# A change to a kernel

A Trainium2 kernel in raw Bass. Each change is traced through the code before it is run; then its result is given, and at the end why.

## The inputs

From the reference program:

~~~python
D_MODEL = 2048
BATCH = 1
SEQ = 512
DEPTH = 1
A_HEADS = 8
A_HEAD_DIM = 64
A_V_DIM = 2 * A_HEAD_DIM
A_WIDTH = A_HEADS * A_V_DIM
B_HEADS = 8
B_Q_LORA = 512
B_KV_LORA = 512
B_NOPE = 128
B_ROPE = 64
B_V_DIM = 128
B_WIDTH = B_HEADS * B_V_DIM
N_BRANCH = 2
ROPE_THETA = 10000.0
NORM_EPS = 1e-6
SUBLN_EPS = 1e-5
Q_BLOCK = 128
A_Q_COLS = A_HEADS * 2 * A_HEAD_DIM
A_K_COLS = A_HEADS * 2 * A_HEAD_DIM
A_V_COLS = A_WIDTH
A_G_COLS = A_WIDTH
B_CQ_COLS = B_Q_LORA
B_CKV_COLS = B_KV_LORA
B_KR_COLS = B_ROPE
B_G_COLS = B_WIDTH
MERGE_COLS = N_BRANCH * D_MODEL
_SIZES = [A_Q_COLS, A_K_COLS, A_V_COLS, A_G_COLS, B_CQ_COLS, B_CKV_COLS, B_KR_COLS, B_G_COLS, MERGE_COLS]
IN_COLS = sum(_SIZES)
SPLIT_POINTS = [int(v) for v in np.cumsum(_SIZES)[:-1]]
kernel_name = "hybrid_diffattn_mla_gated_encoder"
_drawn_inputs = setup_inputs
def setup_inputs(seed: int = 0) -> dict:
    key = jax.random.key(seed)
    ks = jax.random.split(key, 20)
    f32 = jnp.float32
    nrm = lambda k, shape, fan_in: jax.random.normal(k, shape, f32) * (fan_in ** -0.5)
    gain = lambda k, shape: 1.0 + 0.02 * jax.random.normal(k, shape, f32)
    x = jax.random.normal(ks[0], (BATCH, SEQ, D_MODEL), f32)
    offsets = jax.random.randint(ks[1], (BATCH, 1), 0, 1024, dtype=jnp.int32)
    positions = (jnp.arange(SEQ, dtype=jnp.int32)[None, :] + offsets).astype(jnp.int32)
    return {
        "x": x,
        "positions": positions,
        "norm_g": gain(ks[2], (DEPTH, D_MODEL)),
        "w_in": nrm(ks[3], (DEPTH, D_MODEL, IN_COLS), D_MODEL),
        "lam_q1": 0.1 * jax.random.normal(ks[4], (DEPTH, A_HEAD_DIM), f32),
        "lam_k1": 0.1 * jax.random.normal(ks[5], (DEPTH, A_HEAD_DIM), f32),
        "lam_q2": 0.1 * jax.random.normal(ks[6], (DEPTH, A_HEAD_DIM), f32),
        "lam_k2": 0.1 * jax.random.normal(ks[7], (DEPTH, A_HEAD_DIM), f32),
        "a_subln_g": gain(ks[8], (DEPTH, A_V_DIM)),
        "w_oa": nrm(ks[9], (DEPTH, A_WIDTH, D_MODEL), A_WIDTH),
        "q_norm_g": gain(ks[10], (DEPTH, B_Q_LORA)),
        "w_uq": nrm(ks[11], (DEPTH, B_Q_LORA, B_HEADS * (B_NOPE + B_ROPE)), B_Q_LORA),
        "kv_norm_g": gain(ks[12], (DEPTH, B_KV_LORA)),
        "w_ukv": nrm(ks[13], (DEPTH, B_KV_LORA, B_HEADS * (B_NOPE + B_V_DIM)), B_KV_LORA),
        "w_ob": nrm(ks[14], (DEPTH, B_WIDTH, D_MODEL), B_WIDTH),
        "w_out": nrm(ks[15], (DEPTH, D_MODEL, D_MODEL), D_MODEL),
        "final_g": gain(ks[16], (D_MODEL,)),
    }
def setup_inputs(seed=0):
    import zlib
    import numpy as np
    out = dict(_drawn_inputs(seed))
    spreads = {}
    factors = {'norm_g': 5.261,
     'lam_k1': 6.959,
     'lam_q2': 7.335,
     'lam_k2': 2.81,
     'a_subln_g': 8.0,
     'q_norm_g': 8.0,
     'kv_norm_g': 8.0,
     'final_g': 2.904}
    for name, (base, spread) in spreads.items():
        noise = np.random.default_rng([zlib.crc32(name.encode()), seed]).standard_normal(out[name].shape)
        drawn = base * np.exp(spread * noise) if base else spread * noise
        out[name] = __import__('jax').numpy.asarray(drawn.astype(out[name].dtype))
    for name, factor in factors.items():
        out[name] = (out[name] * factor).astype(out[name].dtype)
    return out
~~~

## The kernel

This version passes the check below. Parts that the changes do not touch are left out, as marked.

~~~python
import math
from collections import namedtuple
from contextlib import ExitStack
import concourse.bass as bass
from concourse import mybir
F32 = mybir.dt.float32
F32R = mybir.dt.float32r
I32 = mybir.dt.int32
ALU = mybir.AluOpType
ACT = mybir.ActivationFunctionType
AX_X = mybir.AxisListType.X
P = 128
SEQ, D_MODEL = 512, 2048
TOK = SEQ // P
KT = D_MODEL // P
HEADS = 8
A_DIM, B_NOPE, B_ROPE = 64, 128, 64
LORA = 512
LT = LORA // P
# ... lines 20 to 27 left out
AHEAD = 2
A_STEPS, C_STEPS, B_STEPS = 6, 8, 4
A_READS = 3
A_READ0 = HEADS * A_READS
C0 = HEADS * A_STEPS
KR_STEP, VB_STEP = 2, 4
# ... lines 34 to 38 left out
B0 = C0 + C_STEPS
Y0 = B0 + B_STEPS * HEADS - 2
Y_UNITS = [(0, 0), (1, 0), (0, 1), (1, 1), (2, 0), (2, 1), (3, 0), (3, 1)]
U_STEPS = 4
Y_STEPS = U_STEPS * len(Y_UNITS)
Y_END = Y0 + Y_STEPS
TURN_AT = {13: (0, 1), 14: (2, 3), 17: (4, 5), 18: (6, 7), 25: (8, 9), 26: (10, 11)}
# ... lines 46 to 51 stand in the diff
OWN_RAW = 4
V_SPLIT = 4
PASSES = [("V0", 0, range(V_SPLIT)), ("V", 0, range(V_SPLIT, HALF_K)), ("V1", 0, range(V_SPLIT))]
PASSES += [(kind, g, range(HALF_K)) for g in range(M_GROUPS) for kind in ("X", "Y")]
L_STEPS = KT // 4
OUT_PASSES = [("C", OUT_G, range(L_STEPS)), ("X", OUT_G, range(HALF_K)), ("Y", OUT_G, range(HALF_K)),
# ... lines 58 to 62 left out
        self.hi = n % M_HI
# ... lines 64 to 123 left out
X_PARTS = [(0, slice(0, D_MODEL // 2)), (0, slice(D_MODEL // 2, D_MODEL)), (1, slice(0, D_MODEL // 2)),
# ... lines 125 to 127 left out
HALF_PIECE = SEQ
class Piece:
    def __init__(self, first, loop=0, stride=0):
        self.first = first
        self.slot = first % SLOTS
        self.n = loop * stride + first
        self.turn = loop * (stride // SLOTS) + first // SLOTS
    def after(self, k):
        return self.n + (k + 1)
Place = namedtuple("Place", "hi lo a21 a22 s12_raw s12_lo s12_hi s34_raw s34_lo s34_hi duos turn")
class Head:
    def __init__(self, h, base, loop=0):
        self.h, self.base, self.loop = h, base, loop
        self.own = (base // A_STEPS) % 2
    def piece(self, s):
        return Piece(self.base + s, self.loop, 2 * A_STEPS)
def pair_of_heads(i):
    return Head(i * 2 + 2, 2 * A_STEPS, i), Head(i * 2 + 3, 3 * A_STEPS, i)
def hybrid_encoder(nc, x, positions, norm_g, w_in, lam_q1, lam_k1, lam_q2, lam_k2, a_subln_g, w_oa,
                   q_norm_g, w_uq, kv_norm_g, w_ukv, w_ob, w_out, final_g, consts, out):
# ... lines 148 to 162 stand in the diff
        square_junk = at("square_junk", 96, [P, D_MODEL])
        s12_raw = at("s12_raw", 96, [P, HALF_K, 2, HALF_T])
        s12_lo = at("s12_lo", 96, [P, HALF_K, 2, HALF_T], F32R)
        s12_hi = at("s12_hi", 112, [P, HALF_K, 2, HALF_T], F32R)
        x_tok_in = at("x_tok_in", 128, [P, TOK, D_MODEL])
        s34_hi = at("s34_hi", 128, [P, HALF_K, 2, HALF_T], F32R)
        post_p1 = at("post_p1", 144, [P, 2 * SEQ])
# ... lines 170 to 178 stand in the diff
        dist = at("dist", 88, [P, TOK, SEQ])
# ... lines 180 to 187 stand in the diff
        merged = at("merged", 32, [P, 2, TOK, SEQ])
        sig = at("sig", 48, [P, 2, TOK, SEQ])
        mg_lo = at("mg_lo", 64, [P, KT, SEQ], F32R)
        mg_hi = at("mg_hi", 128, [P, KT, SEQ], F32R)
# ... lines 192 to 195 left out
        o_spare = at("o_spare", 128, [P, KT, SEQ])
        o_spare2 = at("o_spare2", 64, [P, KT, SEQ])
# ... lines 198 to 237 left out
        sin_t = at("sin_t", 196, [P, SEQ])
        kr_hi = at("kr_hi", 198, [P, SEQ], F32R)
        kr_lo = at("kr_lo", 200, [P, SEQ], F32R)
        qr_hl = at("qr_hl", 202, [P, SEQ], F32R)
        v_raw = at("v_raw", 202, [P, TOK, P])
        ones_sq = at("ones_sq", 204, [P, P], F32R)
        cst = at("cst", 204.5, [P, P + 2])
        small = at("small", 205.03125, [P, 160])
# ... lines 246 to 252 stand in the diff
        g_q, g_kv = small[:, 16:20], small[:, 20:24]
        g_sub = small[:, 24:25]
        lam = small[:, 25:26]
        ones = small[:, 26:27]
        mhalf = small[:, 27:31]
        pos_q = small[:, 31:35]
        x_ss, x_var, x_rstd = small[:, 35:39], small[:, 39:43], small[:, 43:47]
        mx, nm = small[:, 47:55], small[:, 55:63]
        sums, rs = small[:, 63:71], small[:, 71:79]
# ... lines 262 to 286 left out
        TR = bank[6]
        OB = bank[7]
        landed = [sem(f"landed{i}") for i in range(SLOTS)]
        hi_ready = sem("hi_ready")
        lo_ready = sem("lo_ready")
        used = sem("used")
# ... lines 293 to 307 left out
        v_full, v_kept, v_in = sem("v_full"), sem("v_kept"), sem("v_in")
# ... lines 309 to 311 left out
        s12_hi_ready, s12_lo_ready, s34_hi_ready, s34_lo_ready = (
            sem("s12_hi_ready"), sem("s12_lo_ready"), sem("s34_hi_ready"), sem("s34_lo_ready"))
# ... lines 314 to 340 left out
        c_squared, c_var_ready, c_rstd_ready, c_scaled, c_turned, c_hi_ready, c_lo_ready = (
            sem("c_squared"), sem("c_var_ready"), sem("c_rstd_ready"), sem("c_scaled"), sem("c_turned"),
            sem("c_hi_ready"), sem("c_lo_ready"))
        c_in = [sem(f"c_in{i}") for i in range(2)]
        rope_up = sem("rope_up")
# ... lines 346 to 359 left out
        LOW, HIGH = slice(0, 64), slice(64, P)
        BH = HEADS
        def b_banks(pair):
            return (ACC[1], ACC[0]) if pair[1] == LOW else (ACC[0], ACC[1])
# ... lines 364 to 390 left out
        def _(sp):
            def load(piece, parts):
                if not isinstance(piece.n, int) or piece.n >= SLOTS:
                    sp.wait_ge(used, piece.n - (SLOTS - 1))
                    sp.nop(nofuse=True)
                for dst, src in parts:
                    sp.dma_start(dst, src).then_inc(landed[piece.slot], 16)
# ... lines 398 to 417 left out
            def up_pieces(h, odd):
                piece = Piece(B0, h, B_STEPS)
                width = B_NOPE + B_ROPE
# ... lines 421 to 450 left out
            def merge_piece(n):
# ... lines 452 to 454 left out
                if st.kind in ("C", "L"):
# ... lines 456 to 458 left out
                    for dst, src in parts:
                        sp.dma_start(dst, src).then_inc(m_in[st.raw], 16)
# ... lines 461 to 473 left out
                for dst, src in parts:
                    sp.dma_start(dst, src).then_inc(m_in[st.raw], 16)
# ... lines 476 to 488 left out
            def residual(dst, cols, done):
                sp.dma_start(dst[:, :, :], x[0, :, cols].rearrange("(t p) c -> p t c", p=P)).then_inc(done, 16)
# ... lines 491 to 506 left out
            sp.dma_start(cst[:, :], consts[:, :]).then_inc(cst_in, 16)
            for i, (t, cols) in enumerate(X_PARTS):
# ... lines 509 to 514 left out
                sp.dma_start(x_tok_in[:, X_HOME[t], cols], x[0, t * P:(t + 1) * P, cols]).then_inc(x_in[i], 16)
            merge_piece(OWN_RAW - 1)
            with nc.allow_non_contiguous_dma("gains by partition"):
                for dst, src in ((g_q, q_norm_g), (g_kv, kv_norm_g), (g_sub_raw, a_subln_g)):
                    sp.dma_start(dst, src[0, :].rearrange("(t p) -> p t", p=P)).then_inc(gains_in, 16)
# ... lines 520 to 523 left out
            sp.dma_start(h_raw[:, 0:HALF_K, HALF_T:SEQ], a21_d.rearrange("p (k c) -> p k c", c=HALF_T)).then_inc(a21_moved, 16)
# ... lines 525 to 529 left out
            for i, src in enumerate((lam_q1, lam_k1, lam_q2, lam_k2)):
                sp.dma_start(lam_in[:, i, :], src.broadcast_to([P, A_DIM])).then_inc(lambdas_in, 16)
# ... lines 532 to 536 left out
            def compressed_in(j):
                cols = slice((1 - j) * LORA, (2 - j) * LORA)
                sp.dma_start(c_tok[:, j, :, :], c_d[:, cols].rearrange("(t p) c -> p t c", p=P)).then_inc(c_in[j], 16)
# ... lines 540 to 582 left out
            for t in range(TOK):
                for n, part_name, cols in FINAL_STORES:
                    sp.wait_ge(scaled_v, t * 2 + n)
                    part_of = {"last": last_x, "start": start}[part_name]
                    sp.dma_start(out[0, t * P:(t + 1) * P, cols], part_of[:, t, :]).then_inc(stored, 16)
            sp.wait_ge(stored, 16 * TOK * (len(FINAL_STORES) + 1))
        @block.gpsimd
        def _(pool):
# ... lines 591 to 594 left out
            pool.memset(ones_sq[:, :].bitcast(F32), 1.0).then_inc(ones_set, 1)
            pool.wait_ge(ones_set, 5)
            def rsqrt(dst, src, ready, n, done):
                pool.wait_ge(ready, n)
                pool.tensor_tensor(dst, src, mhalf[:, 0:src.shape[1]], ALU.pow).then_inc(done, 1)
# ... lines 600 to 607 left out
            pool.memset(ka_lo[LOW, 1, :].bitcast(F32), 0.0).then_inc(zeros_set, 1)
# ... lines 609 to 618 left out
                for t in range(3):
                    halve(h, t)
            for t in range(TOK):
# ... lines 622 to 631 stand in the diff
                    act.wait_ge(use_sem, n_use)
                act.activation(dst, src, ACT.Copy).then_inc(proj_hi, 1)
            def pt_hi(head, t, src):
# ... lines 635 to 637 left out
                act.activation(pt[:, 0, :, (t % 2) * P:(t % 2 + 1) * P],
                               src[:, :].rearrange("p (k c) -> p k c", k=TOK), ACT.Copy).then_inc(pt_hi_ready, 1)
# ... lines 640 to 652 left out
            def gate(head, piece_end, bank_, n_read):
                act.wait_ge(used, piece_end)
# ... lines 655 to 657 left out
            def v_hi_a(head):
# ... lines 659 to 661 left out
                act.activation(v_hl[:, 0, :, :], v_raw[:, :, :], ACT.Copy).then_inc(v_hi_ready, 1)
            def v_hi_b(H):
                act.wait_ge(v_in, H * 16 + 16)
                act.wait_ge(pv_done, H * 2)
                act.activation(v_hl[:, 0, :, :], vb_raw[:, :, :], ACT.Copy).then_inc(v_hi_ready, 1)
            def keep_vb(j):
# ... lines 668 to 676 left out
                else:
                    act.wait_ge(used, C0 + VB_STEP + 2 * g + 2)
                act.activation(vb_keep[:, t, :], SC[2 + j % 2][:, :], ACT.Copy).then_inc(v_kept, 1)
                act.wait_ge(v_kept, TOK + j + 1)
                act.dma_start(v_d[t * P:(t + 1) * P, g * SEQ:(g + 1) * SEQ], vb_keep[:, t, :]).then_inc(v_out[t % 2], 16)
            def c_hi_of(i):
                act.wait_ge(c_turned, i + 1)
                act.activation(c_hi[:, i, :], bank[C_TURN_BANK[i]][:, :], ACT.Copy,
                               scale=(g_kv, g_q)[i // LT][:, i % LT:i % LT + 1]).then_inc(c_hi_ready, 1)
# ... lines 686 to 691 left out
            def square_x(i):
                t, cols = X_PARTS[i]
# ... lines 694 to 701 left out
            def merge_hi(n):
# ... lines 703 to 709 left out
                elif n == OUT0 + 1:
                    act.wait_ge(used, Y_END - 2)
                elif n == OUT0 + 2:
                    act.wait_ge(used, Y_END)
                elif n == N_ALL - 1:
                    act.wait_ge(m_used, MID_END)
                elif n >= M_HI:
                    act.wait_ge(m_used, n - (M_HI - 1))
                act.activation(hi_of(st, 0, st.parts), raw_of(st, 0, st.parts), ACT.Copy).then_inc(m_hi_ready, 1)
            def half_hi(n, half):
                st = MERGE[n]
                act.wait_ge(m_in[st.raw], st.landed)
                if n >= M_HI:
                    act.wait_ge(m_used, n - (M_HI - 1))
                act.activation(hi_of(st, 2 * half, 2 * half + 2), raw_of(st, 2 * half, 2 * half + 2), ACT.Copy
                               ).then_inc(m_hi_ready, 1)
            def unit_hi(i):
                act.wait_ge(x_turned, i + 1)
                half = slice(0, HALF_T) if i < 8 else slice(HALF_T, SEQ)
# ... lines 729 to 733 left out
            def late_hi(j, place=h_place):
# ... lines 735 to 742 left out
                act.activation(place.hi[:, ks, HALF_T:SEQ], whole[:, ks, HALF_T:SEQ], ACT.Copy).then_inc(late_hi_ready, 1)
            def s12_hi_of(j, place=h_place):
                act.wait_ge(s2_ready, 2 * place.turn + j + 1)
                ks = slice(4 * j, 4 * j + 4)
                act.activation(place.s12_hi[:, ks, :, :], place.s12_raw[:, ks, :, :], ACT.Copy).then_inc(s12_hi_ready, 1)
            def s34_hi_of(j, place=h_place):
                act.wait_ge(s3_ready, 2 * place.turn + j + 1)
                act.wait_ge(s4_ready, 2 * place.turn + j + 1)
                if place.turn:
                    act.wait_ge(m_turned, KT)
                ks = slice(4 * j, 4 * j + 4)
                act.activation(place.s34_hi[:, ks, :, :], place.s34_raw[:, ks, :, :], ACT.Copy).then_inc(s34_hi_ready, 1)
            def store_a21(place=h_place):
# ... lines 756 to 758 left out
                act.dma_start(a21_d.rearrange("p (k c) -> p k c", c=HALF_T), place.a21[:, :, :]).then_inc(a21_moved, 16)
            c_rows = (post_p1, post_u2, post_w, post_x)
            def keep_c(half):
# ... lines 762 to 768 left out
                for t in (2 * half, 2 * half + 1):
                    act.activation(c_rows[t][:, :], duo[t][:, :], ACT.Copy).then_inc(v_kept, 1)
# ... lines 771 to 778 left out
            def scale_c(t):
                act.wait_ge(c_rstd_ready, t // 2 + 1)
                act.wait_ge(c_squared, 2 * t + 2)
                for j in range(2):
                    part = c_rows[t][:, j * SEQ:(j + 1) * SEQ]
                    act.activation(part, part, ACT.Copy, scale=c_rstd[:, 2 * t + j:2 * t + j + 1]).then_inc(c_scaled, 1)
                act.wait_ge(c_scaled, 2 * t + 2)
                act.dma_start(c_d[t * P:(t + 1) * P, :], c_rows[t][:, :]).then_inc(v_out[t // 2], 16)
            def keep_p1(g):
# ... lines 788 to 792 left out
                act.activation(post_p1[:, :], duo[0][:, :], ACT.Copy).then_inc(p1_ready, 1)
# ... lines 794 to 817 left out
            def block_out(buf, g, low, right, done):
                cols = group_cols(g, right) if g else slice(right * SEQ, (right + 1) * SEQ)
# ... lines 820 to 912 left out
            def squares(h):
# ... lines 914 to 918 left out
                act.activation(vT_hi[:, :], vT[:, :], ACT.Copy).then_inc(o_square_hi, 1)
            def logarithm(h):
                act.wait_ge(o_summed, h)
                act.activation(vT[:, :], TR[:, :], ACT.Ln, bias=eps_t, scale=1.0 / P).then_inc(o_log_ready, 1)
# ... lines 923 to 925 left out
            def a_step(s, head, cur, prev):
# ... lines 927 to 935 left out
                if s == 2 and cur:
                    act.wait_ge(used, h * A_STEPS + 2)
# ... lines 938 to 946 left out
                if s == 4 and cur:
                    act.wait_ge(used, h * A_STEPS + 4)
# ... lines 949 to 983 left out
            def rope_shift(i, src):
                if not isinstance(i, int) or i > 0:
                    act.wait_ge(rope_done, i)
                for q in range(4):
                    d = (q ^ 1) * 32
                    last = act.activation(rope_sw[d:d + 32, :], src[q * 32:q * 32 + 32, :], ACT.Copy)
                last.then_inc(rope_shifted, 1)
            def rope_his(i):
                act.wait_ge(rope_done, i + 1)
                if i == 0:
                    act.activation(kr_hi[:, :], rope_in[:, :], ACT.Copy).then_inc(rope_hi, 1)
# ... lines 995 to 1001 stand in the diff
                    if q >= 2 * VB_STEP:
                        keep_vb(q - 2 * VB_STEP)
# ... lines 1004 to 1007 left out
                    for i in range(2 * LT):
                        if C_TURN_AT[i] == q:
                            c_hi_of(i)
                    if q == 2 * VB_STEP:
                        act.wait_ge(used, C0 + KR_STEP + 2)
                        act.activation(rope_sw[LOW, :], ACC[1][HIGH, :], ACT.Copy).then_inc(kr_moved, 1)
# ... lines 1014 to 1020 left out
            def b_step(s, h, pair, cur, prev):
# ... lines 1022 to 1035 left out
                if s == 1 and cur:
                    if pair[1] == LOW:
                        act.wait_ge(rope_up, pair[0] + 1)
# ... lines 1039 to 1041 left out
                    act.wait_ge(used, h * B_STEPS + (B0 + 2))
                    act.wait_ge(scored, tile_no(H, 0) - 1)
                    act.activation(k_hl[:, 0, :], b_banks(pair)[1][:, :], ACT.Copy).then_inc(proj_hi, 1)
                if s == 2 and cur:
# ... lines 1046 to 1048 left out
                    act.activation(qr_hl[pair[1], :], rope_in[pair[1], :], ACT.Copy).then_inc(rope_hi, 1)
# ... lines 1050 to 1056 left out
            def b_head(h, pair, prev):
                for s in range(B_STEPS):
                    half = s + AHEAD == B_STEPS + 1 or s + AHEAD == B_STEPS and pair[1] == LOW
# ... lines 1060 to 1067 left out
            with act.Fori(0, HEADS // 2 - 1) as i:
                b_head(i * 2 + 1, (i, HIGH), True)
                b_head(i * 2 + 2, (i + 1, LOW), True)
            last = HEADS - 1
            def quarter_hi(i):
                if i == 0:
                    act.wait_ge(used, B0 + B_STEPS * last)
                    act.wait_ge(head_gated, HEADS)
                heads, toks = slice(4 * (i % 2), 4 * (i % 2) + 4), slice((i // 2) * HALF_T, (i // 2 + 1) * HALF_T)
# ... lines 1077 to 1083 stand in the diff
                act.activation(gb_hl[:, head - HEADS, 0, :], gated[:, head * SEQ:(head + 1) * SEQ], ACT.Copy
                               ).then_inc(g_hi_ready, 1)
            def merged_hi(kt):
                act.wait_ge(m_turned, kt + 1)
                act.activation(mg_hi[:, kt, :], turn_bank(kt)[:, :], ACT.Copy).then_inc(mg_hi_ready, 1)
            for s in range(Y_STEPS):
# ... lines 1090 to 1096 stand in the diff
                    b_step(s - 2, HEADS, None, False, True)
# ... lines 1098 to 1104 stand in the diff
                if s == 3:
                    act.wait_ge(p_turned, tile_no(2 * HEADS - 1, 3))
                if s == 4:
# ... lines 1108 to 1117 left out
            def scale_a(t):
                act.wait_ge(f_rstd_ready, t + 1)
                act.activation(mid[:, t, :], mid[:, t, :], ACT.Copy, scale=f_rstd[:, t:t + 1]).then_inc(scaled_a, 1)
# ... lines 1121 to 1156 left out
        def _(dve):
            chain = [0]
            def link(ins):
# ... lines 1160 to 1169 stand in the diff
                                  ).then_inc(acc_read, 1)
            def pt_lo(head, t, src):
                dve.wait_ge(pt_hi_ready, tile_no(head, t))
                c = slice((t % 2) * P, (t % 2 + 1) * P)
                dve.tensor_tensor(pt[:, 1, :, c], src[:, :].rearrange("p (k c) -> p k c", k=TOK),
                                  pt[:, 0, :, c].bitcast(F32), ALU.subtract).then_inc(pt_lo_ready, 1)
# ... lines 1176 to 1192 left out
            def norm_a(head, t):
# ... lines 1194 to 1204 left out
                dve.scalar_tensor_tensor(e[:, t % 2, 0, :], e[:, t % 2, 0, :], rs[:, b:b + 1], e[:, t % 2, 1, :],
                                         ALU.mult, ALU.subtract).then_inc(p_ready, 1)
# ... lines 1207 to 1221 left out
            def gate_mult(head, src):
                dve.wait_ge(gate_sig, head + 1)
                dve.tensor_tensor(gate_of(head), src[:, :], eg[:, :], ALU.mult).then_inc(acc_read, 1)
# ... lines 1225 to 1263 left out
            def part_lo(st, p0, p1, done):
                dve.tensor_tensor(lo_of(st, p0, p1), raw_of(st, p0, p1), hi_of(st, p0, p1).bitcast(F32),
                                  ALU.subtract).then_inc(done, 1)
# ... lines 1267 to 1271 left out
            def merge_sums(n):
# ... lines 1273 to 1276 left out
                def first(dst, a, b):
                    firsts[0] += 1
                    dve.tensor_tensor(dst, a, b, ALU.subtract).then_inc(m_first, 1)
                dve.wait_ge(m_in[st.raw], st.landed)
                if st.kind == "X":
                    first(p[1], p[1], p[0])
                    dve.wait_ge(m_first, firsts[0])
                    dve.tensor_tensor(p[2], p[2], p[1], ALU.subtract).then_inc(m_sum, 1)
# ... lines 1285 to 1289 left out
            def unit_lo(i):
                dve.wait_ge(h_hi_ready, i + 1)
                half = slice(0, HALF_T) if i < 8 else slice(HALF_T, SEQ)
# ... lines 1293 to 1298 left out
            def late_lo(j, place=h_place):
# ... lines 1300 to 1302 left out
                dve.tensor_tensor(place.lo[:, ks, HALF_T:SEQ], whole[:, ks, HALF_T:SEQ],
                                  place.hi[:, ks, HALF_T:SEQ].bitcast(F32), ALU.subtract).then_inc(late_lo_ready, 1)
            def whole_of(j, place=h_place):
                if place.turn:
# ... lines 1307 to 1309 left out
                    dve.wait_ge(used, Y_END)
# ... lines 1311 to 1320 left out
            def sums_of(j, place=h_place):
# ... lines 1322 to 1328 left out
                dve.tensor_tensor(s2, s1, a11, ALU.subtract).then_inc(s2_ready, 1)
                dve.wait_ge(s2_ready, done)
                dve.tensor_tensor(a12, a12, s2, ALU.subtract).then_inc(s4_ready, 1)
                dve.tensor_tensor(a11, a11, a21, ALU.subtract).then_inc(s3_ready, 1)
# ... lines 1333 to 1572 left out
            def c_lo_of(i):
# ... lines 1574 to 1577 left out
                dve.scalar_tensor_tensor(c_lo[:, i, :], bank[C_TURN_BANK[i]][:, :], (g_kv, g_q)[i // LT][:, i % LT:i % LT + 1],
                                         c_hi[:, i, :].bitcast(F32), ALU.mult, ALU.subtract).then_inc(c_lo_ready, 1)
            def rotate(i, src, read=None):
# ... lines 1581 to 1583 left out
                dve.tensor_tensor(rope_in[:, :], src[:, :], cos_t[:, :], ALU.mult).then_inc(read or rope_cos, 1)
                dve.tensor_tensor(rope_sw[:, :], rope_sw[:, :], sin_t[:, :], ALU.mult).then_inc(rope_sin, 1)
                dve.wait_ge(rope_sin, i + 1)
                if read is None:
                    dve.wait_ge(rope_cos, i)
# ... lines 1589 to 1596 stand in the diff
                    kr_split_lo(Piece(C0 + s + AHEAD))
# ... lines 1598 to 1604 stand in the diff
                    for i in range(2 * LT):
                        if C_TURN_AT[i] == q:
# ... lines 1607 to 1610 left out
                if s == 4:
                    dve.wait_ge(kr_moved, 1)
                    dve.tensor_tensor(kr_sum[LOW, :], ACC[1][LOW, :], rope_sw[LOW, :], ALU.add).then_inc(acc_read, 1)
                    dve.wait_ge(acc_read, A_READ0 + 1)
                    dve.tensor_copy(kr_sum[HIGH, :], kr_sum[LOW, :]).then_inc(kr_summed, 1)
# ... lines 1616 to 1660 left out
            def b_head(h, pair, prev):
                for s in range(B_STEPS):
                    half = s + AHEAD == B_STEPS + 1 or s + AHEAD == B_STEPS and pair[1] == LOW
# ... lines 1664 to 1668 left out
                    if not s and not prev:
                        split_lo(Piece(B0 + s + AHEAD, h, B_STEPS), HALF_PIECE if half else 2 * HALF_PIECE)
            b_head(0, (0, LOW), False)
            with dve.Fori(0, HEADS // 2 - 1) as i:
                b_head(i * 2 + 1, (i, HIGH), True)
                b_head(i * 2 + 2, (i + 1, LOW), True)
            last = HEADS - 1
            def quarter_lo(i):
                dve.wait_ge(ga_hi_ready, i + 1)
                heads, toks = slice(4 * (i % 2), 4 * (i % 2) + 4), slice((i // 2) * HALF_T, (i // 2 + 1) * HALF_T)
# ... lines 1679 to 1685 stand in the diff
                dve.tensor_tensor(gb_hl[:, head - HEADS, 1, :], gated[:, head * SEQ:(head + 1) * SEQ],
                                  gb_hl[:, head - HEADS, 0, :].bitcast(F32), ALU.subtract).then_inc(g_lo_ready, 1)
            def gate_y(u, t):
# ... lines 1689 to 1691 left out
                else:
                    dve.wait_ge(used, Y0 + U_STEPS * (u + 1))
# ... lines 1694 to 1712 left out
            def merged_lo(kt):
                dve.wait_ge(mg_hi_ready, kt + 1)
                dve.tensor_tensor(mg_lo[:, kt, :], turn_bank(kt)[:, :], mg_hi[:, kt, :].bitcast(F32),
                                  ALU.subtract).then_inc(mg_lo_ready, 1)
            for s in range(Y_STEPS):
                if s == 2:
                    gate_y(0, 0)
                    gate_y(0, 1)
# ... lines 1721 to 1727 stand in the diff
                    b_step(s - 2, HEADS, None, False, True)
# ... lines 1729 to 1735 stand in the diff
                    gate_y(0, 2)
                    gate_y(0, 3)
                elif s % U_STEPS == 0 and s:
                    read_unit(s // U_STEPS - 1)
# ... lines 1740 to 1815 left out
        def _(pe):
            def three(dst, lhs_hi, lhs_lo, rhs_hi, rhs_lo, start, stop):
# ... lines 1818 to 1831 stand in the diff
            def scores_a(head, t, first):
                if t == 0:
# ... lines 1834 to 1882 left out
            def feature_sums(done):
                pe.matmul(TR[:, :], ones_sq[:, :], vT_hi[:, :], start=True, stop=False)
                pe.matmul(TR[:, :], ones_sq[:, :], vT_lo[:, :], start=False, stop=True).then_inc(done, 1)
# ... lines 1886 to 1893 left out
            def turn_whole(i):
# ... lines 1895 to 1897 left out
                half = 2 * (i >= 8)
                turn_unit(i, half)
                turn_unit(i, half + 1).then_inc(x_turned, 1)
# ... lines 1901 to 1907 left out
            for i in range(EARLY_UNITS):
                pe.wait_ge(x_normed, 2 if i < HALF_K // 2 else 3)
                turn_unit(i, 1).then_inc(x_turned, 1)
            def block_of(place, which, k, j):
                if which in ("S1", "S2", "S3", "S4"):
                    i = int(which[1]) - 1
                    c = slice(j * P, (j + 1) * P)
                    high, low = ((place.s12_hi, place.s12_lo), (place.s34_hi, place.s34_lo))[i // 2]
# ... lines 1916 to 1919 left out
            def product(st, duo_no, which, part_no):
# ... lines 1921 to 1923 left out
                for j in range(2):
                    hi, lo = block_of(place, which, st.k, j)
                    last = three(dst[:, j * SEQ:(j + 1) * SEQ], hi, lo, w_high, w_low, st.first, st.final)
                return last
            def start_columns(st):
                if st.k < KT // 4 - 1:
                    pe.wait_ge(mg_lo_ready, 4 * st.k + 4)
                else:
                    pe.wait_ge(mg_lo_ready, KT)
# ... lines 1933 to 2128 left out
            def rotary_keys(s):
                piece = Piece(C0 + s)
                pe.wait_ge(lo_ready, piece.after(0))
                for k in range(8):
# ... lines 2133 to 2140 stand in the diff
                    if kt:
                        last = pe.matmul(ACC[1][:, :], both, h_hi[:, kt, :], start=False, stop=kt == KT - 1)
                last.then_inc(used, 1)
            def tail(q):
                if q < 2 * A_STEPS:
                    a_extras(q, HEADS, False, True)
                for i in range(2 * LT):
                    if C_TURN_AT[i] == q:
                        turn_c(i)
            def token_values(g):
                pieces = [Piece(C0 + VB_STEP + 2 * g + half) for half in range(2)]
                for t in range(TOK):
                    j = g * TOK + t
                    if j == 0:
                        pe.wait_ge(c_lo_ready, LT)
                        pe.wait_ge(max_taken, HEADS * TOK)
                    if j >= 2:
                        pe.wait_ge(v_kept, TOK + j - 1)
                    q = slice(t * P, (t + 1) * P)
# ... lines 2160 to 2166 stand in the diff
                    if t < TOK - 1:
                        last.then_inc(v_full, 1)
                    tail(2 * VB_STEP + j)
            for s in range(VB_STEP):
# ... lines 2171 to 2174 left out
                if s < KR_STEP:
                    project(Piece(C0 + s), ACC[s // 2], s % 2, 2, h_hi, h_lo, 8 * (s % 2), lambda: tail(2 * s))
                else:
                    rotary_keys(s)
# ... lines 2179 to 2187 stand in the diff
            def b_extras(s, h, pair, cur, prev):
                H = h + BH
# ... lines 2190 to 2204 left out
            def b_up(h, pair, prev):
                g = h * B_READS + (B_READ0 + 1)
                piece = Piece(B0, h, B_STEPS)
                pe.wait_ge(lo_ready, piece.after(0))
                if not prev:
                    pe.wait_ge(c_lo_ready, 2 * LT)
                    pe.wait_ge(o_normed, HEADS)
# ... lines 2212 to 2225 stand in the diff
                    if s == 0:
                        pe.wait_ge(acc_read, h * B_READS + (B_READ0 + 2))
                    project(Piece(B0 + 2 + s, h, B_STEPS), b_banks(pair)[0], s, 2, h_hi, h_lo, 8 * s)
                    b_extras(2 + s, h, pair, True, prev)
            b_up(0, (0, LOW), False)
            b_gate(0, (0, LOW), False)
            with pe.Fori(0, HEADS // 2 - 1) as i:
                b_up(i * 2 + 1, (i, HIGH), True)
                b_gate(i * 2 + 1, (i, HIGH), True)
                b_up(i * 2 + 2, (i + 1, LOW), True)
                b_gate(i * 2 + 2, (i + 1, LOW), True)
            last_h = HEADS - 1
            b_up(last_h, LAST_PAIR, True)
            def y_block(u, i, t, halves):
                branch = Y_UNITS[u][1]
# ... lines 2241 to 2247 stand in the diff
                    last.then_inc(y_done, 1)
                return last
# ... lines 2250 to 2256 left out
            for s in range(U_STEPS):
                pe.wait_ge(ga_lo_ready, s + 1)
                for i in (2 * (s % 2), 2 * (s % 2) + 1):
                    pe.wait_ge(lo_ready, Piece(Y0 + i).after(0))
                    for t in (2 * (s // 2), 2 * (s // 2) + 1):
# ... lines 2262 to 2266 left out
                        if t == TOK - 1:
                            last.then_inc(used, 1)
# ... lines 2269 to 2272 left out
            for s in range(U_STEPS, Y_STEPS):
                u, i = s // U_STEPS, s % U_STEPS
                pe.wait_ge(lo_ready, Piece(Y0 + s).after(0))
# ... lines 2276 to 2288 left out
                last.then_inc(used, 1)
# ... lines 2290 to 2314 left out
def kernel(**inputs):
# ... lines 2316 to 2321 left out
    half = B_ROPE // 2
# ... lines 2323 to 2335 left out
~~~

## The check

Each version is built for the chip and then run in the instruction-level simulator with its race detector on. The run must end, and the outputs must be finite and agree with the reference within bounds. A version can fail by a data race, a semaphore race, a deadlock, NaN or inf, wrong values, a read of memory that it has not written, or a refusal by the build. The simulator fills memory that was never written with NaN and refuses most reads of bytes that still belong to an earlier tile. The race detector takes semaphore waits and drains, with what follows from them, as order. Queue order serves between TensorE's matmuls and transposes, except in the row-tile case below; on another engine it does not order a compute instruction's write after an earlier compute instruction's read, whatever the distance. It also counts as data races, when nothing orders them, two engines on one PSUM bank and 32-partition quadrant, reads included; two matmuls from different row tiles of one tiling mode into one bank and quadrant; and two Pool instructions in which different Q7 cores both read or both write the same 16 partitions, the cores being counted from each operand's start partition. A wait on an engine's compute instruction covers its earlier compute instructions. Most reads of SBUF or PSUM bytes last written under another tensor's name are refused, padding included.

## Change 1, to the kernel above

~~~diff
--- before.py
+++ after.py
@@ -46,6 +46,11 @@
 TURN_OUT = (12, 13, 14, 15)
 GATED_AT = {2: (8, 9), 3: (12,), 4: (10, 11, 13), 5: (14, 15)}
 HALF_T, HALF_K = SEQ // 2, KT // 2
+BANKS, ROOM_AT, MOVED_BY = 512, (32, 144, 184), 64
+def in_halves(columns):
+    return columns.rearrange("p (j q) -> p j q", j=2)
+def in_pairs(columns):
+    return columns.rearrange("p (q j) -> p j q", j=2)
 M_GROUPS, GROUP = 5, 1024
 OUT_G = M_GROUPS
 M_RAW, M_HI = 6, 3
@@ -148,15 +153,16 @@
     ctx = ExitStack()
     with ctx:
         KB = 1024
-        base = (nc.sbuf_base + 2 * KB - 1) // (2 * KB) * (2 * KB)
-        def at(name, kb, shape, dt=F32):
-            return nc.alloc_sbuf_tensor_at(name, shape, dt, offset=base + int(kb * KB))
+        base = (nc.sbuf_base + BANKS - 1) // BANKS * BANKS
+        def at(name, kb, shape, dt=F32, off=0):
+            room = BANKS * sum(kb >= edge for edge in ROOM_AT)
+            return nc.alloc_sbuf_tensor_at(name, shape, dt, offset=base + int(kb * KB) + room + off)
         def sem(name):
             return ctx.enter_context(nc.semaphore(name))
-        h_hi = at("h_hi", 0, [P, KT, SEQ], F32R)
+        h_hi = at("h_hi", 0, [P, KT, SEQ], F32R, off=MOVED_BY)
         h_lo = at("h_lo", 32, [P, KT, SEQ], F32R)
         h_raw = at("h_raw", 32, [P, KT, SEQ])
-        spare = at("spare", 0, [P, KT, SEQ])
+        spare = at("spare", 0, [P, KT, SEQ], off=MOVED_BY)
         h_raw1 = at("h_raw1", 144, [P, KT, HALF_T])
         m_raw = at("m_raw", 64, [P, OWN_RAW, 4 * SEQ])
         m_lo = at("m_lo", 64, [P, OWN_RAW, 4 * SEQ], F32R)
@@ -170,9 +176,9 @@
         post_u2 = at("post_u2", 148, [P, 2 * SEQ])
         post_w = at("post_w", 152, [P, 2 * SEQ])
         post_x = at("post_x", 156, [P, 2 * SEQ])
-        m_hi = at("m_hi", 160, [P, M_HI, 4 * SEQ], F32R)
-        s34_raw = at("s34_raw", 184, [P, HALF_K, 2, HALF_T])
-        s34_lo = at("s34_lo", 184, [P, HALF_K, 2, HALF_T], F32R)
+        m_hi = at("m_hi", 160, [P, M_HI, 4 * SEQ], F32R, off=MOVED_BY)
+        s34_raw = at("s34_raw", 184, [P, HALF_K, 2, HALF_T], off=MOVED_BY)
+        s34_lo = at("s34_lo", 184, [P, HALF_K, 2, HALF_T], F32R, off=MOVED_BY)
         post_z = at("post_z", 200, [P, 2 * SEQ])
         gated = at("gated", 64, [P, 2 * HEADS * SEQ])
         c_tok = at("c_tok", 80, [P, 2, TOK, SEQ])
@@ -180,8 +186,8 @@
         w_raw = at("w_raw", 96, [P, SLOTS, 1024])
         w_lo = at("w_lo", 96, [P, SLOTS, 1024], F32R)
         w_hi = at("w_hi", 112, [P, SLOTS, 1024], F32R)
-        c_hi = at("c_hi", 128, [P, 2 * LT, SEQ], F32R)
-        rope_n = at("rope_n", 128, [P, SEQ])
+        c_hi = at("c_hi", 128, [P, 2 * LT, SEQ], F32R, off=MOVED_BY)
+        rope_n = at("rope_n", 128, [P, SEQ], off=MOVED_BY)
         c_lo = at("c_lo", 144, [P, 2 * LT, SEQ], F32R)
         ga_hi = at("ga_hi", 0, [P, HEADS, SEQ], F32R)
         ga_lo = at("ga_lo", 16, [P, HEADS, SEQ], F32R)
@@ -246,7 +252,7 @@
         pos_i = at("pos_i", 182, [P, SEQ], I32)
         pos_f = at("pos_f", 184, [P, SEQ])
         lam_in = at("lam_in", 186, [P, 6, A_DIM])
-        assert base + 206 * KB - 336 <= nc.sbuf_usable_end
+        assert base + 206 * KB + len(ROOM_AT) * BANKS - 336 <= nc.sbuf_usable_end
         ident = cst[:, 0:P]
         inv_freq, rope_sign = cst[:, P:P + 1], cst[:, P + 1:P + 2]
         g_in = small[:, 0:KT]
@@ -622,10 +628,12 @@
                 rsqrt(f_rstd[:, t:t + 1], f_var[:, t:t + 1], f_var_ready, t + 1, f_rstd_ready)
         @block.scalar
         def _(act):
-            def split_hi(piece, cols=2 * HALF_PIECE):
+            def split_hi(piece, cols=2 * HALF_PIECE, moving=False):
                 act.wait_ge(landed[piece.slot], (piece.turn + 1) * 32)
-                act.activation(w_hi[:, piece.slot, 0:cols], w_raw[:, piece.slot, 0:cols], ACT.Copy
-                               ).then_inc(hi_ready, 1)
+                dst, src = w_hi[:, piece.slot, 0:cols], w_raw[:, piece.slot, 0:cols]
+                if not moving:
+                    dst, src = in_pairs(dst), in_halves(src)
+                act.activation(dst, src, ACT.Copy).then_inc(hi_ready, 1)
             def proj_split_hi(dst, src, piece_end, n_use, use_sem):
                 act.wait_ge(used, piece_end)
                 if use_sem is not None:
@@ -995,7 +1003,8 @@
             for s in range(C_STEPS):
                 if s == VB_STEP:
                     a_step(s, Head(HEADS, C0), False, True)
-                split_hi(Piece(C0 + s + AHEAD), HALF_PIECE if s == C_STEPS - 1 else 2 * HALF_PIECE)
+                split_hi(Piece(C0 + s + AHEAD), HALF_PIECE if s == C_STEPS - 1 else 2 * HALF_PIECE,
+                         moving=VB_STEP <= s + AHEAD < C_STEPS)
                 if s < VB_STEP:
                     a_step(s, Head(HEADS, C0), False, True)
                 for q in (2 * s, 2 * s + 1):
@@ -1077,7 +1086,7 @@
                 act.activation(ga_hi[:, heads, toks], gated[:, :].rearrange("p (h c) -> p h c", h=2 * HEADS)[:, heads, toks],
                                ACT.Copy).then_inc(ga_hi_ready, 1)
             for s in range(2):
-                split_hi(Piece(B0 + B_STEPS * last + s + AHEAD))
+                split_hi(Piece(B0 + B_STEPS * last + s + AHEAD), moving=True)
                 b_step(s, last, LAST_PAIR, True, True)
             def gated_hi(head):
                 act.wait_ge(head_gated, head + 1)
@@ -1090,7 +1099,7 @@
                 if s >= Y_STEPS - AHEAD:
                     merge_hi(OUT0 + s + AHEAD - Y_STEPS)
                 elif s not in (2, 3):
-                    split_hi(Piece(Y0 + s + AHEAD))
+                    split_hi(Piece(Y0 + s + AHEAD), moving=True)
                 if s < 2:
                     b_step(s + 2, last, LAST_PAIR, True, True)
                 elif s < 5:
@@ -1098,7 +1107,7 @@
                 if s < 3:
                     quarter_hi(s + 1)
                 if s in (2, 3):
-                    split_hi(Piece(Y0 + s + AHEAD))
+                    split_hi(Piece(Y0 + s + AHEAD), moving=True)
                 if s == 2:
                     act.wait_ge(scored, tile_no(2 * HEADS - 1, 3))
                     act.wait_ge(acc_read, B_READS * (HEADS - 1) + B_READ0 + 1)
@@ -1160,10 +1169,12 @@
                 chain[0] += 1
                 ins.then_inc(v_chain, 1)
                 dve.wait_ge(v_chain, chain[0])
-            def split_lo(piece, cols=2 * HALF_PIECE):
+            def split_lo(piece, cols=2 * HALF_PIECE, moving=False):
                 dve.wait_ge(hi_ready, piece.after(0))
-                dve.tensor_tensor(w_lo[:, piece.slot, 0:cols], w_raw[:, piece.slot, 0:cols],
-                                  w_hi[:, piece.slot, 0:cols].bitcast(F32), ALU.subtract).then_inc(lo_ready, 1)
+                dst, src, hi = (a[:, piece.slot, 0:cols] for a in (w_lo, w_raw, w_hi))
+                if not moving:
+                    dst, src, hi = in_halves(dst), in_halves(src), in_pairs(hi)
+                dve.tensor_tensor(dst, src, hi.bitcast(F32), ALU.subtract).then_inc(lo_ready, 1)
             def proj_split_lo(dst, src, n):
                 dve.wait_ge(proj_hi, n)
                 dve.tensor_tensor(dst[:, 1, :], src[:, :], dst[:, 0, :].bitcast(F32), ALU.subtract
@@ -1589,8 +1600,8 @@
                 dve.tensor_tensor(rope_in[:, :], rope_in[:, :], rope_sw[:, :], ALU.add).then_inc(rope_done, 1)
             def kr_split_lo(piece):
                 dve.wait_ge(hi_ready, piece.after(0))
-                of_tiles = w_hi[:, piece.slot, :].rearrange("p (k c) -> p k c", k=8)[:, :, B_ROPE:2 * B_ROPE]
-                raw_tiles = w_raw[:, piece.slot, :].rearrange("p (k c) -> p k c", k=8)[:, :, B_ROPE:2 * B_ROPE]
+                of_tiles = w_hi[:, piece.slot, :].rearrange("p (k c j) -> p j k c", k=4, j=2)[:, :, :, B_ROPE:2 * B_ROPE]
+                raw_tiles = w_raw[:, piece.slot, :].rearrange("p (j k c) -> p j k c", k=4, j=2)[:, :, :, B_ROPE:2 * B_ROPE]
                 dve.tensor_tensor(of_tiles, raw_tiles, of_tiles.bitcast(F32), ALU.subtract).then_inc(lo_ready, 1)
             for s in range(C_STEPS):
                 if KR_STEP <= s + AHEAD < VB_STEP:
@@ -1598,7 +1609,8 @@
                 else:
                     if s == VB_STEP:
                         a_step(s, Head(HEADS, C0), False, True)
-                    split_lo(Piece(C0 + s + AHEAD), HALF_PIECE if s == C_STEPS - 1 else 2 * HALF_PIECE)
+                    split_lo(Piece(C0 + s + AHEAD), HALF_PIECE if s == C_STEPS - 1 else 2 * HALF_PIECE,
+                             moving=VB_STEP <= s + AHEAD < C_STEPS)
                 if s < VB_STEP:
                     a_step(s, Head(HEADS, C0), False, True)
                 for q in (2 * s, 2 * s + 1):
@@ -1679,7 +1691,7 @@
                 dve.tensor_tensor(ga_lo[:, heads, toks], gated[:, :].rearrange("p (h c) -> p h c", h=2 * HEADS)[:, heads, toks],
                                   ga_hi[:, heads, toks].bitcast(F32), ALU.subtract).then_inc(ga_lo_ready, 1)
             for s in range(2):
-                split_lo(Piece(B0 + B_STEPS * last + s + AHEAD))
+                split_lo(Piece(B0 + B_STEPS * last + s + AHEAD), moving=True)
                 b_step(s, last, LAST_PAIR, True, True)
             def gated_lo(head):
                 dve.wait_ge(g_hi_ready, GATED_ORDER.index(head) + 1)
@@ -1721,7 +1733,7 @@
                 if s == Y_STEPS - 1:
                     merge_lo(OUT0)
                 elif s < Y_STEPS - AHEAD and s not in (2, 3):
-                    split_lo(Piece(Y0 + s + AHEAD))
+                    split_lo(Piece(Y0 + s + AHEAD), moving=True)
                 if s < 2:
                     b_step(s + 2, last, LAST_PAIR, True, True)
                 elif s < 5:
@@ -1729,7 +1741,7 @@
                 if s < 3:
                     quarter_lo(s + 1)
                 if s in (2, 3):
-                    split_lo(Piece(Y0 + s + AHEAD))
+                    split_lo(Piece(Y0 + s + AHEAD), moving=True)
                 for head in GATED_AT.get(s, ()):
                     gated_lo(head)
                 if s == U_STEPS:
@@ -1818,14 +1830,20 @@
                 pe.matmul(dst, lhs_hi, rhs_hi, start=start, stop=False)
                 pe.matmul(dst, lhs_hi, rhs_lo, start=False, stop=False)
                 return pe.matmul(dst, lhs_lo, rhs_hi, start=False, stop=stop)
-            def tile(piece, c0, width=P):
-                return w_hi[:, piece.slot, c0:c0 + width], w_lo[:, piece.slot, c0:c0 + width]
+            def columns(piece, c0):
+                return w_hi[:, piece.slot, c0:c0 + SEQ], w_lo[:, piece.slot, c0:c0 + SEQ]
+            def high_tile(piece, k, tiles=8):
+                half = tiles // 2
+                c0 = k % half * P
+                return in_pairs(w_hi[:, piece.slot, 0:tiles * P])[:, k // half, c0:c0 + P]
+            def tile(piece, k, tiles=8):
+                return high_tile(piece, k, tiles), w_lo[:, piece.slot, k * P:(k + 1) * P]
             def project(piece, dst, half, halves, rhs_hi, rhs_lo, k0, midway=None):
                 pe.wait_ge(lo_ready, piece.after(0))
                 for k in range(8):
                     if k == 4 and midway:
                         midway()
-                    hi, lo = tile(piece, k * P)
+                    hi, lo = tile(piece, k)
                     last = three(dst[:, :], hi, lo, rhs_hi[:, k0 + k, :], rhs_lo[:, k0 + k, :],
                                  half == 0 and k == 0, half == halves - 1 and k == 7)
                 last.then_inc(used, 1)
@@ -2133,8 +2151,8 @@
                     if k == 4:
                         tail(2 * s)
                     kt = 8 * (s % 2) + k
-                    both = w_hi[:, piece.slot, k * P:(k + 1) * P]
-                    high = w_hi[:, piece.slot, k * P:k * P + B_ROPE]
+                    both = high_tile(piece, k)
+                    high = both[:, 0:B_ROPE]
                     if kt == 0:
                         pe.matmul(ACC[1][:, :], both, h_hi[:, kt, :], start=True, stop=False)
                     last = pe.matmul(ACC[1][LOW, :], high, h_lo[:, kt, :], start=False, stop=False)
@@ -2160,7 +2178,7 @@
                     for kt in range(LT):
                         if t == 0 and kt % 2 == 0:
                             pe.wait_ge(lo_ready, pieces[kt // 2].after(0))
-                        hi, lo = tile(pieces[kt // 2], kt % 2 * SEQ, SEQ)
+                        hi, lo = columns(pieces[kt // 2], kt % 2 * SEQ)
                         last = three(SC[2 + j % 2][:, :], c_hi[:, kt, q], c_lo[:, kt, q], hi, lo, kt == 0, kt == LT - 1)
                         if t == TOK - 1 and kt % 2:
                             last.then_inc(used, 1)
@@ -2179,9 +2197,9 @@
                 tail(2 * s + 1)
             for g in range(2):
                 token_values(g)
-            def up(piece, c0, dst, which, stride=2 * P):
+            def up(piece, j, dst, which, each=2):
                 for k in range(LT):
-                    hi, lo = tile(piece, k * stride + c0)
+                    hi, lo = tile(piece, k * each + j, LT * each)
                     last = three(dst[:, :], hi, lo, c_hi[:, which * LT + k, :], c_lo[:, which * LT + k, :],
                                  k == 0, k == LT - 1)
                 return last
@@ -2212,14 +2230,14 @@
                 if pair[1] == LOW:
                     if prev:
                         pe.wait_ge(rope_cos, pair[0])
-                    up(piece, P, TR, 1).then_inc(rope_up, 1)
+                    up(piece, 1, TR, 1).then_inc(rope_up, 1)
                 pe.wait_ge(acc_read, g - 1)
-                up(piece, 0, b_banks(pair)[0], 1, 2 * P if pair[1] == LOW else P).then_inc(used, 1)
+                up(piece, 0, b_banks(pair)[0], 1, 2 if pair[1] == LOW else 1).then_inc(used, 1)
                 b_extras(0, h, pair, True, prev)
                 piece = Piece(B0 + 1, h, B_STEPS)
                 pe.wait_ge(lo_ready, piece.after(0))
                 pe.wait_ge(acc_read, g)
-                up(piece, 0, b_banks(pair)[1], 0, P).then_inc(used, 1)
+                up(piece, 0, b_banks(pair)[1], 0, 1).then_inc(used, 1)
                 b_extras(1, h, pair, True, prev)
             def b_gate(h, pair, prev):
                 for s in range(2):
@@ -2241,7 +2259,7 @@
                 g_hi, g_lo = (ga_hi, ga_lo) if branch == 0 else (gb_hl[:, :, 0, :], gb_hl[:, :, 1, :])
                 q = slice(t * P, (t + 1) * P)
                 for k in range(2):
-                    hi, lo = tile(Piece(Y0 + U_STEPS * u + i), k * SEQ, SEQ)
+                    hi, lo = columns(Piece(Y0 + U_STEPS * u + i), k * SEQ)
                     kt = 2 * i + k
                     last = three(y_bank(u, t)[:, :], g_hi[:, kt, q], g_lo[:, kt, q], hi, lo, kt == 0, kt == HEADS - 1)
                 if i == U_STEPS - 1 and t < TOK - 1:
~~~

### Trace

1. The diff, in order.
- Constants and helpers: `BANKS, ROOM_AT, MOVED_BY = 512, (32, 144, 184), 64`, and the views `in_halves` and `in_pairs`.
- `at`: `base` rounds to 512 instead of 2048; 512 bytes of room are added for each edge passed; `off` is new.
- Moved by 64 bytes: `h_hi`, `spare`, `m_hi`, `s34_raw`, `s34_lo`, `c_hi`, `rope_n`. The space assert grows by 1536.
- ACT `split_hi` and DVE `split_lo`: the default form interleaves `w_hi`, and `moving=True` keeps it flat. Call sites pass `moving` for value pieces and Y pieces.
- DVE `kr_split_lo`: new views of `w_hi` and `w_raw`.
- PE: `columns`, `high_tile`, `tile`; users are `project`, `rotary_keys`, `token_values`, `up`, `y_block`.
- No semaphore, wait or PSUM bank changes.

2. Do writer and reader of interleaved `w_hi` agree for 1024 columns? `split_hi` sends raw column j*512+q to address 2q+j. Tile k starts at raw k*128, so j = k//4 and q = (k%4)*128. `high_tile` takes `in_pairs(...)[:, k // half, c0:c0 + P]` with half 4 and c0 = k%4*128. For k=0 that is j 0, q 0; for k=5, j 1, q 128; for k=7, j 1, q 384. These match. `w_lo` stays flat: `split_lo` writes `in_halves(dst)` from `in_halves(src)` less `in_pairs(hi)`, so `w_lo[:, slot, k * P:(k + 1) * P]` is the same tile. `w_lo` lies on `w_raw` at 96 with equal input and output patterns, so each element is replaced at its own address.

3. Half pieces. At 512 columns j covers 256 each; `up(..., each=1)` gives tiles=4, half=2, and k=3 reads j 1, q 128, which is raw 384. `up` with each=2 uses tiles=8 and index 2k+j, equal to the old `k * 2P + c0`. Is the size right per head? Piece 1 is always half, and piece 0 is half when the preceding pair is LOW, that is, for a HIGH head; `2 if pair[1] == LOW else 1` agrees. For head 0, step s=6 splits C0+8 = B0 at full width, and s=7 splits B0+1 at `HALF_PIECE`. This closes.

4. Do the `moving` flags meet the right readers? `VB_STEP <= s + AHEAD < C_STEPS` marks C0+4..C0+7, the pieces `token_values` reads through `columns`. C0+2 and C0+3 are interleaved and read through `high_tile`. Y0 = B0+32-2 = B0+30; the loop for `last` = 7 splits B0+28+2 = Y0 and Y0+1 with `moving=True`, and the Y loop does Y0+2 on. `y_block` reads them flat. This closes.

5. `kr_split_lo`. "(k c j)" with k=4, j=2 gives c=128 and address 256k+2c+j, the same as q = 128k+c in `in_pairs`. The raw view "(j k c)" is 512j+128k+c. Columns 64..127 are overwritten with the low part; `both` takes all 128 and `both[:, 0:B_ROPE]` the high 64. Operands have three free dims (2, 4, 64); the Trainium skill's page on DVE scalar operands names the layout as three 3-D patterns, which this fits if the partition dim is carried apart, as the SBUF page's separate channel count suggests. `lo_ready` is still incremented once.

6. Is a stationary operand with a column step of 2 legal? Every partition still comes from dim 0, and the later step is an element step along the row. The TensorE page gives a far wider column-step range for fast weight load and excludes fp32 from that mode. No refusal is shown.

7. Addresses, relative to `base`, for moved tensors against what follows them.
- `h_hi`: 64 to 32832; `h_lo` starts at 32768+512 = 33280. Clear.
- `c_hi`: 131072+512+64 = 131648, plus 16384 = 148032; `c_lo` starts at 147456+1024 = 148480. Clear.
- `m_hi`: 163840+1024+64 = 164928, plus 24576 = 189504; 184 KiB starts at 188416+1536 = 189952. Clear.
- `s34_raw`, `s34_lo`: 188416+1536+64 = 190016, plus 8*2*256*4 = 16384, ends at 206400. `post_z` at 200 starts at 204800+1536 = 206336. No edge lies between 184 and 200, and `post_z` has no `off`. The last 64 bytes of `s34_lo` are the first 64 of `post_z`.
Before the change, 184+16 = 200 made the two exactly adjacent.

8. Which bytes are shared? The tail of `[P, HALF_K, 2, HALF_T]` is k=7, second half, columns 240..255. `block_of` picks `place.s34_lo` for S3 and S4, and the slice `c = slice(j * P, (j + 1) * P)` with j=1 reaches those columns. For S4 at k=7, j=1, the low operand contains them.

9. Are both live together? `PASSES` holds the group 0 V passes, then X and Y over `range(HALF_K)` for groups 0 to 4, so the S blocks of `h` serve all five groups. The post buffers `post_p1`, `post_u2`, `post_w`, `post_x` at 144..160 and `post_z` at 200 skirt `m_hi` (160..184) and `s34` (184..200), which is a layout for simultaneous use. `keep_p1(g)` writes `post_p1` by group. The lines that write `post_z` are left out, so its first write cannot be quoted. If it is written in any group before the last, later S4 reads meet its bytes.

10. Which form would the failure take? `s34_lo` is filled at turn 0. Each duo holds two banks, so four fill PSUM; a following pass that reuses a duo needs its evacuation waited for. A `post_z` write that is such an evacuation would precede the k=7 read in order, and that read would find bytes last written under another tensor's name: a refusal. If `post_z` is instead a later combination with no wait back to PE, the same bytes form an unordered write and read, a data race. The waits are left out; the refusal is the likelier form.

11. Remaining moves. Could `rope_n` or `spare` read stale bytes? `spare` has `h_hi`'s exact offset, and `rope_n` keeps `c_hi`'s start, so their old relation holds. `mg_hi` and `x_tok_in`, 32 KiB from 128, end at 160 KiB+512, below 160 KiB+1024. `pos_i` at 182 ends at 184 KiB+1024, below `pos_f` at 184 KiB+1536. These close. `small` ends at 205.03125 KiB+640, inside the asserted 206 KiB-336 with the room of 1536 on both sides; `sbuf_base` is not printed, but the growth is small.

12. Weighing: the interleave of `w_hi` closes in every reader. The one fault is the 64-byte overlap of `s34_raw`/`s34_lo` with `post_z`, certain in address and dependent on unprinted writers for liveness, though the five-group passes and the formerly exact fit point to it. The forecast is a refused read of `s34_lo` bytes that `post_z` wrote, with a data race as the next likeliest outcome.

Verdict before the run: it reads memory that it has not written, or goes out of bounds (chance of passing: 25 in 100).

### Result

The version failed with a data race.

~~~text
RaceCondition: Single-core race (core 0)
WRITE(post_z_69) without proper synchronization with prior op WRITE(s34_lo_68) which is DVE instruction #75, but this WRITE is only synchronized with DVE instructions through #70.
Prior Instruction I-2875 : DVE TensorTensor wait:S[s34_hi_ready]>=2 out=[dt.float32r@s34_lo_68_set+2048:[[4096, 128], [1, 2048]]] in=[dt.float32@s34_raw_67_set+2048:[[4096, 128], [1, 2048]], dt.float32@s34_hi_61_set+2048:[[4096, 128], [1, 2048]]] op=AluOpType.subtract  update:S[s34_lo_ready]++1
Current Instruction I-1346 : ACT Activation wait:S[v_kept]>=1 out=[dt.float32@post_z_69_set:[[1024, 128], [1, 512]], dt.float32@small_141_set+99:[[160, 128], [1, 1]]] in=[dt.float32@post_p1_62_set:[[1024, 128], [1, 512]], 0, 1, 0] func=ActivationFunctionType.Square  update:S[c_squared]++1
~~~

## Trying a fix

Step 7 found it: `s34_lo_68` ends at 206400, `post_z_69` begins at 206336. DVE #75 writes elements 2048 to 4095, the tail included; ACT's Square into `post_z` is ordered only through DVE #70. Dropping that `off` restores adjacency; moving `post_z` would reach `ones_sq` at 210432.

~~~diff
--- before.py
+++ after.py
@@ -178,6 +178,6 @@
         post_x = at("post_x", 156, [P, 2 * SEQ])
         m_hi = at("m_hi", 160, [P, M_HI, 4 * SEQ], F32R, off=MOVED_BY)
-        s34_raw = at("s34_raw", 184, [P, HALF_K, 2, HALF_T], off=MOVED_BY)
-        s34_lo = at("s34_lo", 184, [P, HALF_K, 2, HALF_T], F32R, off=MOVED_BY)
+        s34_raw = at("s34_raw", 184, [P, HALF_K, 2, HALF_T])
+        s34_lo = at("s34_lo", 184, [P, HALF_K, 2, HALF_T], F32R)
         post_z = at("post_z", 200, [P, 2 * SEQ])
         gated = at("gated", 64, [P, 2 * HEADS * SEQ])
~~~

Both names now run from 189952 to 206336, where `post_z` begins, and `m_hi` still ends below them at 189504. They keep the 512 bytes of room at edge 184, the other moves and the interleaved `w_hi` stay, and the space total does not grow. The remaining risk is a later fault that the early race hid, such as a left-out tensor just behind `rope_n`, or the step of 2 in the stationary operand. The printed readers all agree, so a pass is likely. Chance of passing: 83 in 100.

The patched version passed the check.

The run confirms the cause: with the two buffers back at 189952, nothing later failed; the patched version was not run on a chip. The patch cures the fault without adding order. It gives up the 64-byte shift of `s34_raw` and `s34_lo`; the other moves and the interleave stay. No run tested the two lines apart. `kr_lo`, also at 200, is cleared by the same lines, so no other printed place needs mending.

## Why change 1 failed

The rule, which the check's text implies, is that two accesses to the same bytes, at least one of them a write, that nothing orders are a race. Before the change, exact adjacency protected these writers, and they needed no wait.

A chip would be exposed as well: the Trainium skill's architecture overview calls unsynced concurrent access a real hazard, and squares landing last would likely corrupt 16 columns that the S4 product reads (not run).

The trace in hindsight. Steps 7 and 8 found the shared 64 bytes and the pair exactly; step 10 chose the wrong form. It held that "the refusal is the likelier form", assuming a `post_z` write that evacuates PSUM and comes in order before PE's read. The message shows an ACT `Square` of `post_p1` against the DVE write of `s34_lo`, so no PE read is involved. Step 10 did name a data race, but only between a `post_z` write and PE.

The printed code pointed to the race. The buffers were exactly adjacent before, so the old kernel had no reason for a wait between their writers, and the diff adds none. `s34_lo` is filled after `s34_hi_ready`, and nothing printed ties a `post_z` writer to `s34_lo_ready`.

Step 7 also left out `kr_lo` at 200, which starts at the same 206336 and overlapped the same tail. Step 12 and the verdict repeat step 10's wrong form, and step 12's "one fault" leaves out `kr_lo` as step 7 does.

To carry over. When a change shifts an SBUF buffer, compare its new start and end with every buffer that it was clear of before. If two now overlap, look for an order between their accesses, writes against writes included, and expect a race where there is none, since disjoint buffers needed no wait between them.
